# A change to a kernel

A Trainium2 kernel in Tile for eight cores. Each change is traced through the code before it is run; then its result is given, and at the end why.

## The inputs

From the reference program:

~~~python
D_MODEL = 2048
BATCH = 1
SEQ = 512
DEPTH = 1
MIX_W = D_MODEL
POOL_W = MIX_W // 4
POOL_WINDOWS = (2, 4, 8, 16)
POOL_GROUP = POOL_W // len(POOL_WINDOWS)
GLA_W = MIX_W // 4
GLA_HEADS = 4
GLA_DV = GLA_W // GLA_HEADS
GLA_DK = GLA_DV // 2
GLA_RANK = 16
GLA_GATE_NORM = 16.0
GLA_CHUNK = 64
NSA_W = MIX_W // 2
NSA_HEAD_DIM = 64
NSA_HEADS = NSA_W // NSA_HEAD_DIM
NSA_GROUPS = 4
NSA_KV_W = NSA_GROUPS * NSA_HEAD_DIM
CMP_BLOCK = 32
CMP_STRIDE = 16
CMP_HIDDEN = 256
SLC_BLOCK = 64
N_SELECT = 16
WINDOW = 512
NSA_QBLOCK = 32
FORCE_BONUS = 100.0
FFN_HIDDEN = -(-8 * D_MODEL // (3 * 256)) * 256
EPS = 1e-6
IN_SIZES = (
    POOL_W,
    GLA_HEADS * GLA_DK,
    GLA_HEADS * GLA_DK,
    GLA_W,
    GLA_W,
    GLA_RANK,
    NSA_W,
    NSA_KV_W, NSA_KV_W,
    NSA_KV_W, NSA_KV_W,
    NSA_KV_W, NSA_KV_W,
    NSA_HEADS * 3,
)
IN_W = sum(IN_SIZES)
kernel_name = 'hybrid_pool_gla_nsa_block'
_drawn_inputs = setup_float32
def setup_float32(seed: int = 0) -> dict:
    key = jax.random.key(0)
    ks = jax.random.split(key, 20)
    f32 = jnp.float32
    nrm = lambda k, shape, scale: jax.random.normal(k, shape, f32) * scale
    L, D = DEPTH, D_MODEL
    return {
        'x': nrm(ks[0], (BATCH, SEQ, D), 1.0),
        'c': nrm(ks[1], (BATCH, D), 1.0),
        'norm_mix_gain': 1.0 + nrm(ks[2], (L, D), 0.05),
        'norm_ffn_gain': 1.0 + nrm(ks[3], (L, D), 0.05),
        'w_mod': nrm(ks[4], (L, D, 6 * D), 0.5 * D ** -0.5),
        'b_mod': nrm(ks[5], (L, 6 * D), 0.02),
        'w_in': nrm(ks[6], (L, D, IN_W), D ** -0.5),
        'w_out': nrm(ks[7], (L, MIX_W, D), MIX_W ** -0.5),
        'pool_w': nrm(ks[8], (L, len(POOL_WINDOWS), POOL_GROUP, POOL_GROUP), POOL_GROUP ** -0.5),
        'pool_scale': 1.0 + nrm(ks[9], (L, POOL_W), 0.1),
        'gla_w_gk_up': nrm(ks[10], (L, GLA_RANK, GLA_HEADS * GLA_DK), GLA_RANK ** -0.5),
        'gla_b_gk': nrm(ks[11], (L, GLA_HEADS * GLA_DK), 0.02),
        'gla_norm_gain': 1.0 + nrm(ks[12], (L, GLA_DV), 0.05),
        'nsa_q_gain': 1.0 + nrm(ks[13], (L, NSA_HEAD_DIM), 0.05),
        'nsa_k_gain': 1.0 + nrm(ks[14], (L, 3, NSA_HEAD_DIM), 0.05),
        'nsa_cmp_pos': nrm(ks[15], (L, 2, CMP_BLOCK, NSA_HEAD_DIM), 0.02),
        'nsa_cmp_w1': nrm(ks[16], (L, 2, CMP_BLOCK * NSA_HEAD_DIM, CMP_HIDDEN), (CMP_BLOCK * NSA_HEAD_DIM) ** -0.5),
        'nsa_cmp_w2': nrm(ks[17], (L, 2, CMP_HIDDEN, NSA_HEAD_DIM), CMP_HIDDEN ** -0.5),
        'w_ffn_in': nrm(ks[18], (L, D, 2 * FFN_HIDDEN), D ** -0.5),
        'w_ffn_out': nrm(ks[19], (L, FFN_HIDDEN, D), FFN_HIDDEN ** -0.5),
    }
def setup_float32(seed=0):
    import zlib
    import numpy as np
    out = dict(_drawn_inputs(seed))
    spreads = {}
    factors = {'norm_mix_gain': 4.135,
     'norm_ffn_gain': 3.877,
     'pool_scale': 4.072,
     'gla_w_gk_up': 3.573,
     'gla_b_gk': 38.889,
     'gla_norm_gain': 8.0,
     'nsa_q_gain': 8.0,
     'nsa_k_gain': 8.0,
     'nsa_cmp_pos': 34.26}
    for name, (base, spread) in spreads.items():
        noise = np.random.default_rng([zlib.crc32(name.encode()), seed]).standard_normal(out[name].shape)
        drawn = base * np.exp(spread * noise) if base else spread * noise
        out[name] = jnp.asarray(drawn.astype(out[name].dtype))
    for name, factor in factors.items():
        out[name] = (out[name] * factor).astype(out[name].dtype)
    return out
def setup_inputs():
    return {k: jnp.asarray(v).astype(jnp.bfloat16) for k, v in setup_float32(0).items()}
~~~

## The kernel

This version passes the check below.

~~~python
from contextlib import ExitStack
import ml_dtypes
import numpy as np
import concourse.bass as bass
import concourse.tile as tile
from concourse import mybir
BF = mybir.dt.bfloat16
F32 = mybir.dt.float32
ACT = mybir.ActivationFunctionType
ALU = mybir.AluOpType
AX = mybir.AxisListType
GROUPS = [list(range(8))]
NEG = -30000.0
EPS = 1e-6
ds = bass.ds
def input_shard_spec():
    ab = ("core_a", "core_b")
    all8 = ("core_a", "core_b", "hbm")
    return {
        "norm_mix_gain": (None, all8),
        "norm_ffn_gain": (None, all8),
        "w_out": (None, None, all8),
        "pool_w": (None, ab, None, "hbm"),
        "pool_scale": (None, all8),
        "gla_w_gk_up": (None, None, ab),
        "gla_b_gk": (None, ab),
        "gla_norm_gain": (None, "hbm"),
        "w_ffn_out": (None, all8, None),
    }
def _tables():
    q = np.arange(128)
    ident = np.eye(128)
    mask_q = np.where(q[None, :] > q[:, None], NEG, 0.0)
    mask_k = mask_q.T.copy()
    blk = np.kron(np.eye(2), np.ones((64, 64)))
    j = np.arange(64)
    gmask = np.tile(np.where(j[:, None] <= j[None, :], 1.0, 0.0), (2, 1))
    t = np.arange(512)
    n = np.arange(32)
    bad = (t[:, None] < 16 * n[None, :] + 31) | (n[None, :] == 31)
    cm = np.where(bad, NEG, 0.0)
    cmask_q = cm.reshape(4, 128, 32).transpose(1, 0, 2).reshape(128, 128)
    cmask_k = np.zeros((128, 512))
    cmask_k[:32] = cm.T
    shared = np.concatenate([ident, mask_q, mask_k, blk, gmask, cmask_q, cmask_k], axis=1)
    krow = np.zeros((5, 544))
    krow[0] = 1.0
    krow[1, 32:] = krow[3, 32:] = 16 * (t // 16)
    krow[2, 32:] = krow[4, 32:] = t % 16
    krow[1, :32] = krow[3, :32] = 16 * n + 16
    krow[2, :32] = krow[4, :32] = 15
    krow = np.concatenate([krow, krow[:, 32:]], axis=1)
    qrow = np.zeros((8, 5, 3, 2, 512))
    for c in range(8):
        for h in range(2):
            s = np.float32(2.0 ** (-8.0 * (2 * c + h + 1) / 16))
            hi = np.float32(ml_dtypes.bfloat16(s))
            lo = np.float32(ml_dtypes.bfloat16(s - hi))
            qrow[c, 1:3, :, h] = hi
            qrow[c, 3:5, :, h] = lo
    band = np.zeros((4, 512, 512))
    for g, w in enumerate((2, 4, 8, 16)):
        for tt in range(512):
            lo_ = max(tt + 1 - w, 0)
            band[g, lo_ : tt + 1, tt] = 1.0 / (tt + 1 - lo_)
            band[g, tt, tt] -= 1.0
    bb = np.zeros((8, 128, 3, 128))
    for c in range(8):
        b = band[c // 2]
        bb[c, :, 0] = b[0:128, 0:128]
        bb[c, :, 1] = b[128:256, 128:256]
        bb[c, :, 2] = b[128:256, 256:384]
    bf = lambda a: a.astype(ml_dtypes.bfloat16)
    return bf(shared), bf(krow), bf(qrow.reshape(8, 5, 3072)), bf(bb.reshape(8, 128, 384))
def kernel(tc, ins, outs):
    with ExitStack() as ctx:
        _body(ctx, tc, tc.nc, ins, outs[0])
def _body(ctx, tc, nc, ins, out):
    sb_sh, sb_kr, sb_qr, sb_bb = _tables()
    t_sh = nc.inline_tensor(sb_sh, name="t_shared")
    t_kr = nc.inline_tensor(sb_kr, name="t_krow")
    t_qr = nc.inline_tensor(sb_qr, name="t_qrow")
    t_bb = nc.inline_tensor(sb_bb, name="t_band")
    nc.scalar.preload_act_table_set("natural_log_exp_and_others")
    pid = nc.partition_id()
    grp = pid // 2
    par = pid % 2
    act = nc.scalar.activation
    V = nc.vector
    G = nc.gpsimd
    PE = nc.tensor
    def sync_dep(later, earlier):
        tc.add_manual_dep(
            later.ins,
            earlier.ins.name,
            mybir.DependencyInfo(mybir.DependencyClass.Sync, mybir.DependencyReason.DATA),
            reason="issue order",
        )
    def after(later, earlier):
        tc.add_manual_dep(
            later.ins,
            earlier.ins.name,
            mybir.DependencyInfo(mybir.DependencyClass.NoSync, mybir.DependencyReason.SCHED_ONLY),
            reason="issue order",
        )
    persist = ctx.enter_context(tc.sbuf_pool(name="persist", bufs=1))
    psp = ctx.enter_context(tc.psum_pool(name="psp", bufs=3))
    psg = ctx.enter_context(tc.psum_pool(name="psg", bufs=2))
    pss = ctx.enter_context(tc.psum_pool(name="pss", bufs=3))
    def psP(shape=(128, 512), dtype=F32):
        return psp.tile(list(shape), dtype, tag="pp", name="pp")
    def psG(shape=(128, 512), dtype=F32):
        return psg.tile(list(shape), dtype, tag="pg", name="pg")
    def psS(shape=(128, 512), dtype=F32):
        return pss.tile(list(shape), dtype, tag="ps", name="ps")
    P = lambda shape, dt, name: persist.tile(shape, dt, name=name)
    shared = P([128, 1216], BF, "shared")
    ident = shared[:, 0:128]
    mask_q = shared[:, 128:256]
    mask_k = shared[:, 256:384]
    blk1 = shared[:, 384:512]
    gmask = shared[:, 512:576]
    cmask_q = shared[:, 576:704]
    cmask_k = shared[0:32, 704:1216]
    eps_t = P([128, 1], F32, "eps_t")
    one_t = P([128, 1], F32, "one_t")
    ones_bf = P([128, 128], BF, "ones_bf")
    ones8 = P([8, 128], F32, "ones8")
    id32 = P([128, 128], F32, "id32")
    wout = P([128, 8, 2, 256], BF, "wout")
    xown = P([128, 2, 512], BF, "xown")
    x1 = P([128, 2, 512], F32, "x1")
    modv = P([128, 8], F32, "modv")
    shf_t = P([128, 16], BF, "shf_t")
    mixG = P([128, 512], BF, "mixG")
    mixN = [P([128, 256], BF, f"mixN{t}") for t in range(2)]
    mallG = P([128, 8, 512], BF, "mallG")
    mallN = [P([128, 8, 256], BF, f"mallN{t}") for t in range(2)]
    y = [P([128, 2, 256], BF, f"y{t}") for t in range(2)]
    yall = [P([128, 8, 2, 256], BF, f"yall{t}") for t in range(2)]
    ssr = [P([1, 256], F32, f"ssr{t}") for t in range(2)]
    ssg = [P([8, 256], F32, f"ssg{t}") for t in range(2)]
    gat = P([64, 8, 128], F32, "gat")
    gatA = gat[0:4]
    gatS = gat[32:34]
    row = P([64, 128], F32, "row")
    rowA = row[0:4]
    rowS = row[32:34]
    prm = P([128, 16], F32, "prm")
    big = ctx.enter_context(tc.sbuf_pool(name="big", bufs=1))
    wmB = [big.tile([128, 16, 256], BF, name=f"wmB{j}", offset=8192 * j) for j in range(4)]
    right = ExitStack()
    keep = ctx.enter_context(tc.sbuf_pool(name="keep", bufs=1, side="right"))
    proj = right.enter_context(tc.sbuf_pool(name="proj", bufs=1, side="right"))
    hT = proj.tile([128, 16, 512], BF, name="hT")
    wD = proj.tile([128, 16, 592], BF, name="wD")
    wT = proj.tile([128, 16, 390], BF, name="wT")
    wmA = keep.tile([128, 2, 16, 256], BF, name="wmA", tag="wma")
    c1_stack = ExitStack()
    c1 = c1_stack.enter_context(
        tc.collective(
            replica_groups=GROUPS,
            shared_outs=[gatA, gatS, mallG[:]] + [m[:] for m in mallN + yall + ssg],
            sems=9,
        )
    )
    sem_it = iter(c1.sems)
    def send(dst, src, pattern):
        sem = next(sem_it)
        inc = c1.remote_dma_broadcast_einops(dst, src, remote_sem=sem, repeat=pattern)
        return lambda: c1.wait_inc(sem, inc, acquire=[dst])
    ep = persist
    x_sb = [big.tile([128, 2048], BF, name=f"x_sb{i}", offset=4096 * i) for i in range(4)]
    cc = ep.tile([128, 16], BF, name="cc")
    brow = ep.tile([8, 256], BF, name="brow")
    bcol = ep.tile([128, 2, 8], F32, name="bcol")
    sqj = [big.tile([128, 2048], BF, name=f"sqj{i}", offset=16384 + 4096 * i) for i in range(2)]
    ssx = ep.tile([128, 8], F32, name="ssx")
    modA = ep.tile([128, 8, 4], F32, name="modA")
    modc = ep.tile([128, 4], F32, name="modc")
    cs = ep.tile([128, 16], F32, name="cs")
    ct = ep.tile([128, 16], F32, name="ct")
    csb = P([128, 16], BF, "csb")
    xo = proj.tile([128, 4, 256], BF, name="xo")
    bmod = ins["b_mod"].rearrange("o (j d) -> (o j) d", j=6)
    nc.scalar.dma_start(brow[0:6, :], bmod[:, ds(pid * 256, 256)])
    nc.scalar.dma_start(brow[6:7, :], ins["norm_mix_gain"][:, :])
    nc.scalar.dma_start(brow[7:8, :], ins["norm_ffn_gain"][:, :])
    nc.sync.dma_start(cc[:], ins["c"].rearrange("o (p k) -> (o p) k", p=128))
    wmod = ins["w_mod"][0].rearrange("(p k) (j d) -> p k j d", p=128, j=6)
    for j in range(2):
        nc.sync.dma_start(wmA[:, j], wmod[:, :, j, ds(pid * 256, 256)])
    for i in range(4):
        nc.sync.dma_start(x_sb[i][:], ins["x"][0, i * 128 : (i + 1) * 128, :])
    G.dma_start(shared[:], t_sh[:, :])
    raw = keep.tile([128, 8], BF, name="raw")
    cw2 = keep.tile([128, 2, 2, 64], BF, name="cw2")
    gkup = keep.tile([128, 2, 64], BF, name="gkup")
    pw = keep.tile([128, 64], BF, name="pw")
    band = keep.tile([128, 3, 128], BF, name="band")
    posr = keep.tile([16, 2, 128], BF, name="posr")
    pcol = lambda ap: ap.rearrange("o d -> d o")
    for r in range(2):
        G.dma_start(gkup[64:80, r, :], ins["gla_w_gk_up"][0])
        G.dma_start(raw[64 * r : 64 * r + 64, 3:4], pcol(ins["gla_b_gk"][:, :]))
    G.dma_start(band[:], t_bb.rearrange("c p (a b) -> c p a b", a=3)[ds(pid, 1)].rearrange("o p a b -> (o p) a b"))
    G.dma_start(pw[:], ins["pool_w"][0, 0])
    G.dma_start(raw[0:64, 4:5], pcol(ins["gla_norm_gain"][:, :]))
    G.memset(raw[64:128, 2:3], 0.0)
    V.memset(prm[0:64, 8:9], 0.125)
    V.memset(prm[64:128, 8:9], 1.0)
    V.memset(prm[0:64, 9:10], 1.0 / 16)
    V.memset(prm[64:128, 9:10], -1.0 / 16)
    V.memset(eps_t[:], EPS)
    V.memset(one_t[:], 1.0)
    V.memset(ones_bf[:], 1.0)
    V.memset(ones8[:], 1.0)
    V.tensor_copy(id32[:], ident)
    def log_sigmoid(dst, src, tmp):
        act(tmp, src, ACT.Abs)
        act(tmp, tmp, ACT.Exp, scale=-1.0)
        act(tmp, tmp, ACT.Ln, bias=one_t[0 : tmp.shape[0], :])
        V.scalar_tensor_tensor(dst, src, 0.0, tmp, op0=ALU.min, op1=ALU.subtract)
    log_sigmoid(cs[:], cc[:], ct[:])
    act(cs[:], cs[:], ACT.Exp)
    V.tensor_mul(csb[:], cs[:], cc[:])
    pb0 = psG((128, 2, 8), BF)
    for h in range(2):
        PE.transpose(pb0[:, h, :], brow[:, h * 128 : h * 128 + 128], ident[0:8, 0:8])
    V.tensor_copy(bcol[:], pb0[:])
    pA = psG((128, 4))
    for j in range(2):
        for h in range(2):
            for k in range(16):
                PE.matmul(pA[:, 2 * j + h : 2 * j + h + 1], lhsT=wmA[:, j, k, h * 128 : h * 128 + 128], rhs=csb[:, k : k + 1], start=(k == 0), stop=(k == 15))
    V.tensor_tensor(modc.rearrange("p (j h) -> p j h", j=2), pA.rearrange("p (j h) -> p j h", j=2), bcol[:, :, 0:2].rearrange("p h j -> p j h"), op=ALU.add)
    V.scalar_tensor_tensor(modc[:, 2:4], modc[:, 2:4], 1.0, bcol[:, :, 6], op0=ALU.add, op1=ALU.mult)
    pr0 = psG((128, 128))
    PE.transpose(pr0[0:4, :], modc[:], id32[:])
    rowA_w = V.tensor_copy(rowA, pr0[0:4, :])
    got_a = send(gatA, rowA, "R q p -> S q R p")
    trig_a = c1.last_trigger
    after(G.tensor_copy(prm[:, 3:4], raw[:, 3:4]), trig_a)
    got_a()
    after(G.dma_start(raw[64:128, 4:5], pcol(ins["pool_scale"][:, :])), trig_a)
    for r in range(2):
        after(G.dma_start(raw[64 * r : 64 * r + 64, 1:2], pcol(ins["nsa_k_gain"][0, r + 1 : r + 2, :])), trig_a)
        after(G.dma_start(raw[64 * r : 64 * r + 64, 0:1], pcol(ins["nsa_q_gain"][:, :])), trig_a)
    after(G.dma_start(raw[0:64, 2:3], pcol(ins["nsa_k_gain"][0, 0:1, :])), trig_a)
    after(G.dma_start(posr[:], ins["nsa_cmp_pos"][0].rearrange("v (j a) d -> j v (a d)", a=2)), trig_a)
    for kv in range(2):
        after(G.dma_start(cw2[:, kv], ins["nsa_cmp_w2"][0, kv].rearrange("(j p) h -> p j h", p=128)), trig_a)
    G.tensor_copy(prm[:, 0:5], raw[:, 0:5])
    G.tensor_scalar(prm[:, 0:1], prm[:, 0:1], 0.125, None, op0=ALU.mult)
    def x_scale(i):
        act(sqj[i % 2][:], x_sb[i][:], ACT.Square, accum_out=ssx[:, i : i + 1])
        act(ssx[:, 4 + i : 5 + i], ssx[:, i : i + 1], ACT.Ln, scale=1.0 / 2048, bias=eps_t[:])
        act(ssx[:, 4 + i : 5 + i], ssx[:, 4 + i : 5 + i], ACT.Exp, scale=-0.5)
        V.tensor_scalar(x_sb[i][:], x_sb[i][:], ssx[:, 4 + i : 5 + i], None, op0=ALU.mult)
    def x_turn(i):
        for hf in range(2):
            pt = (psS if hf else psP)((128, 8, 128), BF)
            for k in range(8):
                kk = hf * 8 + k
                PE.transpose(pt[:, k, :], x_sb[i][:, kk * 128 : (kk + 1) * 128], ident)
            dst = hT[:, hf * 8 : hf * 8 + 8, i * 128 : (i + 1) * 128]
            if hf == 0 or i < 2:
                V.tensor_copy(dst, pt[:])
            else:
                act(dst, pt[:], ACT.Copy)
    def x_modulate(t):
        for k in range(16):
            r, h = k // 2, k % 2
            v = hT[:, k, 256 * t : 256 * t + 256]
            if k % 5 in (1, 3):
                act(v, v, ACT.Identity, scale=modA[:, r, 2 + h : 3 + h], bias=modA[:, r, h : h + 1])
            else:
                V.tensor_scalar(v, v, modA[:, r, 2 + h : 3 + h], modA[:, r, h : h + 1], op0=ALU.mult, op1=ALU.add)
    x_scale(0)
    x_turn(0)
    x_scale(1)
    x_turn(1)
    x_scale(2)
    x_scale(3)
    pm = psG((128, 8, 4))
    for r in range(8):
        PE.transpose(pm[:, r, :], gatA[:, r, :], id32[0:4, 0:4])
    V.tensor_copy(modA[:], pm[:])
    x_modulate(0)
    x_turn(2)
    x_turn(3)
    x_modulate(1)
    after(G.tensor_copy(prm[:, 0:3], raw[:, 0:3]), trig_a)
    after(G.tensor_copy(prm[:, 4:5], raw[:, 4:5]), trig_a)
    G.tensor_scalar(prm[:, 0:1], prm[:, 0:1], 0.125, None, op0=ALU.mult)
    win = ins["w_in"][0].rearrange("(k p) n -> p k n", p=128)
    def wcol(dst, off, w, eng=nc.sync):
        return eng.dma_start(dst, win[:, :, ds(off, w)])
    held = wcol(wD[:, :, 512:576], 1536 + pid * 64, 64)
    sync_dep(held, rowA_w)
    nc.sync.dma_start(wD[:, :, 576:592], win[:, :, 2048:2064])
    wcol(wD[:, :, 384:448], 512 + grp * 64, 64)
    wcol(wD[:, :, 448:512], 768 + grp * 64, 64)
    wcol(wD[:, :, 256:320], 3088 + grp * 64, 64)
    wcol(wD[:, :, 320:384], 3344 + grp * 64, 64)
    wcol(wD[:, :, 128:192], 3600 + grp * 64, 64)
    wcol(wD[:, :, 192:256], 4112 + grp * 64, 64)
    wcol(wD[:, :, 0:128], 2064 + pid * 128, 128)
    wcol(wT[:, :, 134:198], 1024 + pid * 64, 64)
    wcol(wT[:, :, 198:262], 1088 + grp * 128 - par * 64, 64)
    wcol(wT[:, :, 262:390], grp * 128, 128)
    wcol(wT[:, :, 0:64], 3856 + grp * 64, 64)
    wcol(wT[:, :, 64:128], 4368 + grp * 64, 64)
    wcol(wT[:, :, 128:134], 4624 + pid * 6, 6)
    cw1 = keep.tile([128, 2, 16, 256], BF, name="cw1", tag="wma")
    for kv in range(2):
        nc.sync.dma_start(cw1[:, kv], ins["nsa_cmp_w1"][0, kv].rearrange("(j p) h -> p j h", p=128))
    for j in range(4):
        nc.sync.dma_start(wmB[j][:], wmod[:, :, j + 2, ds(pid * 256, 256)])
    wo = ins["w_out"][0]
    nc.sync.dma_start(wout[:, :, 0, :], wo[1024:2048].rearrange("(r p) n -> p r n", p=128))
    nc.sync.dma_start(wout[0:64, :, 1, :], wo[512:1024].rearrange("(r p) n -> p r n", p=64))
    nc.sync.dma_start(wout[64:128, :, 1, :], wo[0:512].rearrange("(r p) n -> p r n", p=64))
    bmB = bcol
    wk = ExitStack()
    wp = wk.enter_context(tc.sbuf_pool(name="wp", bufs=1))
    W = lambda shape, dt, name, **kw: wp.tile(shape, dt, name=name, **kw)
    kaug = W([69, 1056], BF, "kaug")
    qaug = W([69, 3, 2, 512], BF, "qaug")
    after(G.dma_start(kaug[64:69, :], t_kr[:, :]), trig_a)
    after(G.dma_start(qaug[64:69], t_qr.rearrange("c r (b h t) -> c r b h t", b=3, h=2)[ds(pid, 1)].rearrange("o r b h t -> (o r) b h t")), trig_a)
    def proj_d(c0, w, halves=1):
        p = psP()
        n = 512 // halves
        for t in range(halves):
            for k in range(16):
                PE.matmul(p[0:w, n * t : n * t + n], lhsT=wD[:, k, c0 : c0 + w], rhs=hT[:, k, n * t : n * t + n], start=(k == 0), stop=(k == 15))
        return p
    pgl = proj_d(512, 80, 2)
    lowT = W([128, 512], BF, "lowT", tag="lt")
    glr = big.tile([64, 512], F32, name="glr", offset=40448)
    V.tensor_copy(lowT[64:80, :], pgl[64:80, :])
    V.tensor_copy(glr[:], pgl[0:64, :])
    pz = psG()
    PE.matmul(pz[:], lhsT=gkup[64:80].rearrange("p a b -> p (a b)"), rhs=lowT[64:80, :], start=True, stop=True)
    zz = W([128, 512], F32, "zz")
    ftmp = big.tile([128, 512], F32, name="ftmp", offset=42496)
    gsl = big.tile([64, 512], F32, name="gsl", offset=38400)
    V.tensor_scalar(zz[:], pz[:], prm[:, 3:4], None, op0=ALU.add)
    log_sigmoid(zz[:], zz[:], ftmp[:])
    pqk = proj_d(384, 128)
    vkv = W([128, 4, 2, 65], BF, "vkv")
    gvu = W([128, 4, 256], BF, "gvu")
    gatesr = W([128, 4, 6], F32, "gatesr")
    G.memset(vkv[:, :, :, 64:65], 1.0)
    rst = W([128, 512], BF, "rst")
    G.memset(rst[:], 1.0)
    G.memset(rst.rearrange("p (c t) -> p c t", t=64)[:, :, 0:1], 0.0)
    bcs = big.tile([128, 512], F32, name="bcs", offset=32768)
    V.tensor_tensor_scan(bcs[:], rst[:], zz[:], 0.0, op0=ALU.mult, op1=ALU.add)
    bv = bcs.rearrange("p (c t) -> p c t", t=64)
    dif = zz.rearrange("p (c t) -> p c t", t=64)
    V.tensor_tensor(dif, bv, bv[:, :, 31:32].to_broadcast([128, 8, 64]), op=ALU.subtract)
    V.tensor_scalar(zz[:], zz[:], 1280.0, -1280.0, op0=ALU.min, op1=ALU.max)
    act(zz[:], zz[:], ACT.Exp, scale=prm[:, 9:10])
    qk = W([128, 512], BF, "qk")
    V.scalar_tensor_tensor(qk[:], pqk[:], prm[:, 8:9], zz[:], op0=ALU.mult, op1=ALU.mult)
    kt0 = W([64, 512], BF, "kt0")
    V.tensor_copy(kt0[:], qk[64:128, :])
    alp = W([64, 8], F32, "alp")
    V.tensor_tensor(alp[:, 0:7], bv[0:64, 0:7, 63], bv[0:64, 0:7, 31], op=ALU.subtract)
    V.tensor_tensor(alp[:, 0:7], alp[:, 0:7], bv[0:64, 1:8, 31], op=ALU.add)
    act(alp[:, 0:7], alp[:, 0:7], ACT.Exp, scale=1.0 / 16)
    qh = W([64, 7, 64], BF, "qh")
    V.tensor_tensor(qh[:], qk[0:64, 64:512].rearrange("p (c t) -> p c t", t=64), alp[:, 0:7].unsqueeze(2).to_broadcast([64, 7, 64]), op=ALU.mult)
    def head_norm(p):
        sq = W([128, 512], BF, "sqo", bufs=2)
        act(sq[:], p[:], ACT.Square)
        p2 = psS()
        PE.matmul(p2[:], lhsT=blk1, rhs=sq[:], start=True, stop=True)
        r = W([128, 512], F32, "rr", bufs=2)
        act(r[:], p2[:], ACT.Ln, scale=1.0 / 64, bias=eps_t[:])
        act(r[:], r[:], ACT.Exp, scale=-0.5)
        return r
    pc = proj_d(256, 128)
    ppos = psS((128, 2, 16), BF)
    for kv in range(2):
        PE.transpose(ppos[:, kv, :], posr[:, kv, :], ident[0:16, 0:16])
    posT = W([128, 2, 16], BF, "posT")
    V.tensor_copy(posT[:], ppos[:])
    bks = []
    for kv in range(2):
        sl = slice(64 * kv, 64 * kv + 64)
        two = W([128, 512], BF, "two", bufs=2)
        V.memset(two[64:128, 511:512], 0.0)
        act(two[0:64, :], pc[sl, :], ACT.Copy)
        V.tensor_copy(two[64:128, 0:511], pc[sl, 1:512])
        bk = W([128, 16, 31], BF, "bk", bufs=2)
        tv = two.rearrange("p (n j r) -> p r j n", j=8, r=2)[:, 0]
        for hf in range(2):
            V.tensor_tensor(bk[:, 8 * hf : 8 * hf + 8, :], tv[:, :, hf : hf + 31], posT[:, kv, 8 * hf : 8 * hf + 8].unsqueeze(2).to_broadcast([128, 8, 31]), op=ALU.add)
        bks.append(bk)
    pk = proj_d(128, 128)
    r = head_norm(pk)
    for b in range(2):
        sl = slice(64 * b, 64 * b + 64)
        V.scalar_tensor_tensor(kaug[0:64, 32 + 512 * b : 544 + 512 * b], pk[sl, :], prm[sl, 1:2], r[sl, :], op0=ALU.mult, op1=ALU.mult)
    pq = proj_d(0, 128)
    r = head_norm(pq)
    for h in range(2):
        sl = slice(64 * h, 64 * h + 64)
        V.scalar_tensor_tensor(qaug[0:64, 0, h, :], pq[sl, :], prm[sl, 0:1], r[sl, :], op0=ALU.mult, op1=ALU.mult)
        for b in (1, 2):
            G.tensor_copy(qaug[0:64, b, h, :], qaug[0:64, 0, h, :])
    G.dma_start(xo[:], ins["x"][0].rearrange("(i p) d -> p i d", p=128)[:, :, ds(pid * 256, 256)])
    def tok(i):
        p = psP()
        for k in range(16):
            PE.matmul(p[:, 0:390], lhsT=hT[:, k, i * 128 : (i + 1) * 128], rhs=wT[:, k, :], start=(k == 0), stop=(k == 15))
        act(vkv[:, i, :, 0:64], p[:, 0:128].rearrange("p (b d) -> p b d", b=2), ACT.Copy)
        V.tensor_copy(gatesr[:, i, :], p[:, 128:134])
        V.tensor_copy(gvu[:, i, :], p[:, 134:390])
    def mod_b(js):
        pB = psG((128, 4))
        for n, j in enumerate(js):
            for h in range(2):
                for k in range(16):
                    PE.matmul(pB[:, 2 * n + h : 2 * n + h + 1], lhsT=wmB[j][:, k, h * 128 : h * 128 + 128], rhs=csb[:, k : k + 1], start=(k == 0), stop=(k == 15))
        j = js[0]
        V.tensor_tensor(modv[:, 2 * j : 2 * j + 4].rearrange("p (j h) -> p j h", j=2), pB.rearrange("p (j h) -> p j h", j=2), bmB[:, :, 2 + j : 4 + j].rearrange("p h j -> p j h"), op=ALU.add)
    mx = W([128, 2, 3, 2, 2], BF, "mx")
    PT = [{}, {}]
    def pass1(t, b):
        q0 = 256 * t
        if b == 0:
            s = psS((128, 2, 2, 32))
            for h in range(2):
                for i in range(2):
                    qs = qaug[:, 0, h, q0 + 128 * i : q0 + 128 * i + 128]
                    PE.matmul(s[:, h, i, :], lhsT=qs, rhs=kaug[:, 0:32], start=True, stop=False)
                    PE.matmul(s[:, h, i, :], lhsT=ident, rhs=cmask_q[:, (2 * t + i) * 32 : (2 * t + i) * 32 + 32], start=False, stop=True)
            mf = W([128, 2, 2], F32, "mf", bufs=2)
            V.tensor_reduce(mf[:], s[:], axis=AX.X, op=ALU.max)
            V.tensor_scalar(mx[:, t, 0], mf[:], -15000.0, -1.0, op0=ALU.max, op1=ALU.mult)
        else:
            k0 = 32 + 512 * (b - 1)
            for h in range(2):
                for i in range(2):
                    n = 128 * (2 * t + i + 1)
                    s = psS()
                    qs = qaug[:, b, h, q0 + 128 * i : q0 + 128 * i + 128]
                    PE.matmul(s[:, 0:n], lhsT=qs, rhs=kaug[:, k0 : k0 + n], start=True, stop=False)
                    PE.matmul(s[:, n - 128 : n], lhsT=ident, rhs=mask_q, start=False, stop=True)
                    V.tensor_reduce(mx[:, t, b, h, i : i + 1], s[:, 0:n], axis=AX.X, op=ALU.max, negate=True)
    def mrow(t, b):
        q0 = 256 * t
        pmx = psS((128, 2, 2, 128))
        for h in range(2):
            for i in range(2):
                PE.matmul(pmx[64:65, h, i, :], lhsT=mx[:, t, b, h, i : i + 1], rhs=ident, start=True, stop=True)
        act(qaug[64:65, b, :, q0 : q0 + 256], pmx[64:65].rearrange("p h i q -> p h (i q)"), ACT.Copy)
    def pass2(t, b):
        q0 = 256 * t
        if b == 0:
            s = psP((128, 2, 256))
            for h in range(2):
                PE.matmul(s[0:32, h, :], lhsT=kaug[:, 0:32], rhs=qaug[:, 0, h, q0 : q0 + 256], start=True, stop=False)
                PE.matmul(s[0:32, h, :], lhsT=ident[0:32, 0:32], rhs=cmask_k[:, q0 : q0 + 256], start=False, stop=True)
            pp = L([32, 2, 256], BF, "ppc", bufs=2)
            act(pp[:], s[0:32], ACT.Exp)
            PT[t][0] = pp
            return
        k0 = 32 + 512 * (b - 1)
        for h in range(2):
            for g in range(t + 1):
                s = psP()
                c0 = 0
                for k in (2 * g, 2 * g + 1):
                    lo = max(128 * k, q0)
                    n = q0 + 256 - lo
                    diag = 128 * k >= q0
                    PE.matmul(s[:, c0 : c0 + n], lhsT=kaug[:, k0 + 128 * k : k0 + 128 * k + 128], rhs=qaug[:, b, h, lo : lo + n], start=True, stop=not diag)
                    if diag:
                        PE.matmul(s[:, c0 : c0 + 128], lhsT=ident, rhs=mask_k, start=False, stop=True)
                    PT[t][b, h, k] = (c0, lo)
                    c0 += n
                pp = L([128, c0], BF, f"pp{t}{b}{h}{g}")
                act(pp[:], s[:, 0:c0], ACT.Exp)
                for k in (2 * g, 2 * g + 1):
                    PT[t][b, h, k] = (pp, *PT[t][b, h, k])
    def pv(i):
        t = i // 2
        q0 = 256 * t
        o = psS((128, 6, 65))
        for h in range(2):
            PE.matmul(o[:, 3 * h, :], lhsT=PT[t][0][:, h, i * 128 - q0 : i * 128 - q0 + 128], rhs=vcmp[:], start=True, stop=True)
            for b in (1, 2):
                for k in range(i + 1):
                    pp, c0, lo = PT[t][b, h, k]
                    c = c0 + i * 128 - lo
                    PE.matmul(o[:, 3 * h + b, :], lhsT=pp[:, c : c + 128], rhs=vkv[:, k, b - 1, :], start=(k == 0), stop=(k == i))
        dn = L([128, 6], F32, "dn", bufs=2)
        V.tensor_scalar(dn[:], o[:, :, 64], 1e-30, None, op0=ALU.max)
        V.reciprocal(dn[:], dn[:])
        V.tensor_mul(dn[:], dn[:], gates[:, i, :])
        ob = L([128, 6, 64], F32, "ob", bufs=2)
        V.tensor_tensor(ob[:], o[:, :, 0:64], dn[:].unsqueeze(2).to_broadcast([128, 6, 64]), op=ALU.mult)
        obv = ob.rearrange("p (h b) d -> p h b d", b=3)
        on = L([128, 2, 64], F32, "on", bufs=2)
        onb = L([128, 2, 64], BF, "onb", bufs=4)
        V.tensor_add(on[:], obv[:, :, 0, :], obv[:, :, 1, :])
        V.tensor_add(onb[:], on[:], obv[:, :, 2, :])
        return onb
    def turn(i, onb):
        t = i // 2
        pt = psG((128, 128), BF)
        PE.transpose(pt[:], onb.rearrange("p h d -> p (h d)"), ident)
        act(mixN[t][:, (i % 2) * 128 : (i % 2) * 128 + 128], pt[:], ACT.Copy)
    def send_n(t):
        return send(mallN[t][:], mixN[t][:], "R p f -> S p R f")
    R = [None, None]
    po_t = {}
    sqs = {}
    def out_shared(t):
        q0 = 256 * t
        p = po_t[t] = [(psS if t else psP)((128, 256)) for _ in range(2)]
        for m in range(2):
            for r_ in range(8):
                PE.matmul(p[m][:], lhsT=wout[:, r_, 1, m * 128 : m * 128 + 128], rhs=mallG[:, r_, q0 : q0 + 256], start=(r_ == 0), stop=False)
    def out_own(t):
        q0 = 256 * t
        p = po_t[t]
        sq = L([128, 2, 256], BF, "sqy", bufs=2)
        for m in range(2):
            for r_ in range(8):
                PE.matmul(p[m][:], lhsT=wout[:, r_, 0, m * 128 : m * 128 + 128], rhs=mallN[t][:, r_, :], start=False, stop=(r_ == 7))
            V.scalar_tensor_tensor(x1[:, m, q0 : q0 + 256], p[m][:], modv[:, m : m + 1], xown[:, m, q0 : q0 + 256], op0=ALU.mult, op1=ALU.add)
            V.tensor_scalar(y[t][:, m, :], x1[:, m, q0 : q0 + 256], modv[:, 4 + m : 5 + m], None, op0=ALU.mult)
            act(sq[:, m, :], x1[:, m, q0 : q0 + 256], ACT.Square)
        sqs[t] = sq
        return send(yall[t].rearrange("p r a q -> p r (a q)"), y[t].rearrange("p a q -> p (a q)"), "R p f -> S p R f")
    def row_sums(t):
        p2 = psG((128, 256))
        for m in range(2):
            PE.matmul(p2[0:1, :], lhsT=ones_bf[:, 0:1], rhs=sqs[t][:, m, :], start=(m == 0), stop=(m == 1))
        act(ssr[t][:], p2[0:1, :], ACT.Copy)
        return send(ssg[t][:], ssr[t][:], "R o f -> S (R o) f")
    def rstd(t):
        pR = psG((128, 256))
        PE.matmul(pR[:], lhsT=ones8[:], rhs=ssg[t][:], start=True, stop=True)
        R[t] = lw.tile([128, 256], F32, name=f"R{t}")
        act(R[t][:], pR[:], ACT.Ln, scale=1.0 / 2048, bias=eps_t[:])
        act(R[t][:], R[t][:], ACT.Exp, scale=-0.5)
    tok(0)
    ptk = psG((128, 4, 64), BF)
    for i in range(4):
        PE.transpose(ptk[:, i, :], kt0[:, i * 128 : (i + 1) * 128], ident[0:64, 0:64])
    ktm = W([128, 4, 64], BF, "ktm")
    V.tensor_copy(ktm[:], ptk[:])
    pa = psG((128, 4, 64))
    for c in range(8):
        b0 = 64 * (c % 2)
        PE.matmul(pa[b0 : b0 + 64, c // 2, :], lhsT=kt0[:, c * 64 : c * 64 + 64], rhs=qk[0:64, c * 64 : c * 64 + 64], start=True, stop=True)
    at = W([128, 4, 128], BF, "at")
    G.memset(at[:], 0.0)
    for r_ in range(2):
        sl = slice(64 * r_, 64 * r_ + 64)
        V.tensor_tensor(at[sl, :, sl], pa[sl], gmask[sl].unsqueeze(1).to_broadcast([64, 4, 64]), op=ALU.mult)
    tok(1)
    mod_b((0, 1))
    pass1(0, 1)
    pass1(0, 2)
    tok(2)
    ph = psS((128, 4, 32))
    for kv in range(2):
        for hf in range(2):
            for j in range(16):
                PE.matmul(ph[:, kv * 2 + hf, 0:31], lhsT=cw1[:, kv, j, hf * 128 : hf * 128 + 128], rhs=bks[kv][:, j, :], start=(j == 0), stop=(j == 15))
    hid = W([128, 4, 32], F32, "hid")
    htmp = W([128, 4, 32], F32, "htmp")
    hls = W([128, 4, 32], F32, "hls")
    hsb = W([128, 4, 32], BF, "hsb")
    c31 = slice(0, 31)
    V.tensor_copy(hid[:, :, c31], ph[:, :, c31])
    log_sigmoid(hls[:, :, c31], hid[:, :, c31], htmp[:, :, c31])
    act(hls[:, :, c31], hls[:, :, c31], ACT.Exp)
    V.tensor_mul(hsb[:, :, c31], hls[:, :, c31], hid[:, :, c31])
    mrow(0, 1)
    mrow(0, 2)
    pass1(1, 1)
    tok(3)
    pt = psS((128, 2, 512), BF)
    for i in range(4):
        for a in range(2):
            PE.transpose(pt[:, a, i * 128 : (i + 1) * 128], xo[:, i, a * 128 : (a + 1) * 128], ident)
    V.tensor_copy(xown[:], pt[:])
    right.close()
    lw = ctx.enter_context(tc.sbuf_pool(name="lw", bufs=1, side="right", reuse_waits="tile"))
    att = ExitStack()
    lp = att.enter_context(tc.sbuf_pool(name="att", bufs=1, side="right", reuse_waits="tile"))
    L = lambda shape, dt, name, **kw: lp.tile(shape, dt, name=name, **kw)
    mod_b((2, 3))
    V.scalar_tensor_tensor(modv[:, 4:6], modv[:, 4:6], 1.0, bmB[:, :, 7], op0=ALU.add, op1=ALU.mult)
    pr1 = psG((128, 128))
    PE.transpose(pr1[32:34, :], modv[:, 2:4], id32[:])
    V.tensor_copy(rowS, pr1[32:34, :])
    wf1 = {}
    f1 = ins["w_ffn_in"][0].rearrange("(k p) n -> p k n", p=128)
    def load_f1(js):
        for j in js:
            wf1[j] = big.tile([128, 4, 1408], BF, name=f"wf1_{j}", offset=11264 * j)
            ks = slice(4 * j, 4 * j + 4)
            nc.sync.dma_start(wf1[j][:, :, 0:640], f1[:, ks, ds(pid * 704 + 64, 640)])
            nc.sync.dma_start(wf1[j][:, :, 640:704], f1[:, ks, ds(pid * 704, 64)])
            nc.sync.dma_start(wf1[j][:, :, 704:1408], f1[:, ks, ds(pid * 704 + 5632, 704)])
    load_f1((0, 1))
    def w1(m, k, g):
        c0 = 640 if m == 5 else (0, 768)[g] + 128 * m
        return wf1[k // 4][:, k % 4, c0 : c0 + 128]
    wf2 = lw.tile([128, 6, 2048], BF, name="wf2")
    f2 = ins["w_ffn_out"][0]
    nc.sync.dma_start(wf2[:, 0:5, :], f2[64:704].rearrange("(k p) n -> p k n", p=128))
    nc.sync.dma_start(wf2[0:64, 5, :], f2[0:64])
    pass2(0, 1)
    pass2(0, 2)
    pass1(1, 2)
    pkv = psS((128, 2, 64))
    for kv in range(2):
        for hf in range(2):
            PE.matmul(pkv[0:31, kv, :], lhsT=hsb[:, kv * 2 + hf, c31], rhs=cw2[:, kv, hf, :], start=(hf == 0), stop=(hf == 1))
    vcmp = W([32, 65], BF, "vcmp")
    kcn = W([32, 64], BF, "kcn")
    ssc = W([32, 2], F32, "ssc")
    G.memset(vcmp[:], 0.0)
    G.memset(kcn[:], 0.0)
    V.tensor_copy(vcmp[0:31, 0:64], pkv[0:31, 1, :])
    G.memset(vcmp[:, 64:65], 1.0)
    act(htmp[0:31, 0:2, :].rearrange("p a b -> p (a b)"), pkv[0:31, 0, :], ACT.Square, accum_out=ssc[0:31, 0:1])
    act(ssc[0:31, 1:2], ssc[0:31, 0:1], ACT.Ln, scale=1.0 / 64, bias=eps_t[0:31, :])
    act(ssc[0:31, 1:2], ssc[0:31, 1:2], ACT.Exp, scale=-0.5)
    V.tensor_scalar(kcn[0:31, :], pkv[0:31, 0, :], ssc[0:31, 1:2], None, op0=ALU.mult)
    pu = [psG((128, 4, 128)) for _ in range(2)]
    for c in range(8):
        b0 = 64 * (c % 2)
        PE.matmul(pu[c % 2][0:64, c // 2, :], lhsT=ktm[b0 : b0 + 64, c // 2, :], rhs=gvu[b0 : b0 + 64, c // 2, 0:128], start=True, stop=True)
    wst = big.tile([64, 7, 128], F32, name="wst", offset=34816)
    wsb = W([64, 7, 128], BF, "wsb")
    for c in range(7):
        u = pu[c % 2][0:64, c // 2, :]
        if c == 0:
            V.tensor_copy(wst[:, 0, :], u)
        else:
            V.scalar_tensor_tensor(wst[:, c, :], wst[:, c - 1, :], alp[:, c - 1 : c], u, op0=ALU.mult, op1=ALU.add)
        G.tensor_copy(wsb[:, c, :], wst[:, c, :])
    ptc = psS((128, 32), BF)
    PE.transpose(ptc[0:64, :], kcn[:], ident[0:32, 0:32])
    V.tensor_scalar(kaug[0:64, 0:32], ptc[0:64, :], prm[0:64, 2:3], None, op0=ALU.mult)
    mrow(1, 1)
    mrow(1, 2)
    pass1(0, 0)
    pass1(1, 0)
    pass2(1, 1)
    pass2(1, 2)
    log_sigmoid(gsl[:], glr[:], ftmp[0:64, :])
    act(gsl[:], gsl[:], ACT.Exp)
    G.tensor_mul(gsl[:], gsl[:], glr[:])
    po = psG()
    for i in range(4):
        PE.matmul(po[:, i * 128 : i * 128 + 128], lhsT=gvu[:, i, 0:128], rhs=at[:, i, :], start=True, stop=False)
        for c in (2 * i, 2 * i + 1):
            if c:
                PE.matmul(po[:, c * 64 : c * 64 + 64], lhsT=wsb[:, c - 1, :], rhs=qh[:, c - 1, :], start=False, stop=(c % 2 == 1))
    sqo = W([128, 512], BF, "sqo", bufs=2)
    act(sqo[:], po[:], ACT.Square)
    prr = psG()
    PE.matmul(prr[:], lhsT=ones_bf[:], rhs=sqo[:], start=True, stop=True)
    rr = W([128, 512], F32, "rr", bufs=2)
    act(rr[0:64, :], prr[0:64, :], ACT.Ln, scale=1.0 / 128, bias=eps_t[0:64, :])
    act(rr[0:64, :], rr[0:64, :], ACT.Exp, scale=-0.5)
    G.tensor_mul(gsl[:], gsl[:], rr[0:64, :])
    V.scalar_tensor_tensor(mixG[0:64, :], po[0:64, :], prm[0:64, 4:5], gsl[:], op0=ALU.mult, op1=ALU.mult)
    pd = psG((128, 4, 128))
    for j in range(4):
        PE.matmul(pd[:, j, :], lhsT=gvu[:, j, 128:256], rhs=band[:, 0 if j == 0 else 1, :], start=True, stop=(j == 0))
        if j:
            PE.matmul(pd[:, j, :], lhsT=gvu[:, j - 1, 128:256], rhs=band[:, 2, :], start=False, stop=True)
    dT = W([128, 512], BF, "dT", tag="lt")
    act(dT[:], pd.rearrange("p a b -> p (a b)"), ACT.Copy)
    py = psG()
    PE.matmul(py[64:128, :], lhsT=pw[:], rhs=dT[:], start=True, stop=True)
    V.tensor_scalar(mixG[64:128, :], py[64:128, :], prm[64:128, 4:5], None, op0=ALU.mult)
    load_f1((2, 3))
    mrow(0, 0)
    mrow(1, 0)
    send_s = send(gatS, rowS, "R q p -> S q R p")
    send_g = send(mallG[:], mixG[:], "R p f -> S p R f")
    gates = W([128, 4, 6], F32, "gates")
    gtmp = W([128, 4, 6], F32, "gtmp")
    log_sigmoid(gates[:], gatesr[:], gtmp[:])
    act(gates[:], gates[:], ACT.Exp)
    for h in range(2):
        V.memset(gates[0:31, 0, 3 * h : 3 * h + 1], 0.0)
    pass2(0, 0)
    pass2(1, 0)
    o0 = pv(0)
    o1 = pv(1)
    o2 = pv(2)
    turn(0, o0)
    turn(1, o1)
    wn0 = send_n(0)
    o3 = pv(3)
    turn(2, o2)
    turn(3, o3)
    wn1 = send_n(1)
    send_s()
    send_g()
    out_shared(0)
    out_shared(1)
    pm2 = psG((128, 8, 2))
    for r_ in range(8):
        PE.transpose(pm2[:, r_, :], gatS[:, r_, :], id32[32:34, 32:34])
    V.tensor_copy(shf_t.rearrange("p (r h) -> p r h", h=2), pm2[:])
    wn0()
    wy0 = out_own(0)
    wn1()
    wy1 = out_own(1)
    ws0 = row_sums(0)
    ws1 = row_sums(1)
    att.close()
    wk.close()
    fp = ctx.enter_context(tc.sbuf_pool(name="fp", bufs=1, reuse_waits="tile"))
    fr = ctx.enter_context(tc.sbuf_pool(name="fr", bufs=1, side="right", reuse_waits="tile"))
    F = lambda shape, dt, name, **kw: fp.tile(shape, dt, name=name, **kw)
    pbias = psG((128, 12))
    bias = F([128, 12], F32, "bias")
    for m in range(6):
        for g in range(2 if m < 5 else 1):
            for k in range(16):
                PE.matmul(pbias[:, 2 * m + g : 2 * m + g + 1], lhsT=w1(m, k, g), rhs=shf_t[:, k : k + 1], start=(k == 0), stop=(k == 15))
    V.tensor_copy(bias[:, 0:11], pbias[:, 0:11])
    x1t = F([128, 4, 256], F32, "x1t")
    gfB = F([128, 256], F32, "gfB")
    gfx = F([128, 2, 128], F32, "gfx")
    for a in range(2):
        V.tensor_copy(gfx[:, a, :], modv[:, 6 + a : 7 + a].to_broadcast([128, 128]))
    pgf = psG((128, 256))
    for a in range(2):
        PE.matmul(pgf[:, a * 128 : a * 128 + 128], lhsT=gfx[:, a, :], rhs=id32[:], start=True, stop=True)
    V.tensor_copy(gfB[:], pgf[:])
    rs = [fr.tile([128, 8, 256], BF, name=f"rs{i}") for i in range(4)]
    fin = [F([128, 256], BF, f"fin{i}") for i in range(4)]
    fall = [F([128, 8, 256], BF, f"fall{i}") for i in range(4)]
    part = [mallG.rearrange("p r f -> p (r f)")[:, 2048 * i : 2048 * i + 2048] for i in range(2)]
    part += [m.rearrange("p r f -> p (r f)") for m in mallN]
    hh = [F([128, 6, 256], BF, f"hh{t}") for t in range(2)]
    def ffn_in(t):
        for m in range(6):
            tg = F([128, 2, 256], F32, "tg", bufs=2)
            p = psP((128, 2, 256))
            if m < 5:
                for g in range(2):
                    for k in range(16):
                        PE.matmul(p[:, g, :], lhsT=w1(m, k, g), rhs=yall[t][:, k // 2, k % 2, :], start=(k == 0), stop=(k == 15))
                V.tensor_tensor(tg[:], p[:], R[t][:].unsqueeze(1).to_broadcast([128, 2, 256]), op=ALU.mult)
                act(tg[:, 0, :], tg[:, 0, :], ACT.Silu, bias=bias[:, 2 * m : 2 * m + 1])
                V.scalar_tensor_tensor(hh[t][:, m, :], tg[:, 1, :], bias[:, 2 * m + 1 : 2 * m + 2], tg[:, 0, :], op0=ALU.add, op1=ALU.mult)
            else:
                for k in range(16):
                    PE.matmul(p[:, 0, :], lhsT=w1(m, k, 0), rhs=yall[t][:, k // 2, k % 2, :], start=(k == 0), stop=(k == 15))
                V.tensor_tensor(tg[:, 0, :], p[:, 0, :], R[t][:], op=ALU.mult)
                act(tg[0:64, 1, :], tg[64:128, 0, :], ACT.Identity, bias=bias[64:128, 10:11])
                act(tg[0:64, 0, :], tg[0:64, 0, :], ACT.Silu, bias=bias[0:64, 10:11])
                V.tensor_mul(hh[t][0:64, 5, :], tg[0:64, 0, :], tg[0:64, 1, :])
    def ffn_out(i):
        t, j = i // 2, i % 2
        for a in range(4):
            p = psP()
            for k in range(6):
                kp = 128 if k < 5 else 64
                PE.matmul(p[:], lhsT=hh[t][0:kp, k, j * 128 : j * 128 + 128], rhs=wf2[0:kp, k, a * 512 : a * 512 + 512], start=(k == 0), stop=(k == 5))
            if a % 2:
                act(part[i][:, a * 512 : a * 512 + 512], p[:], ACT.Copy)
            else:
                V.tensor_copy(part[i][:, a * 512 : a * 512 + 512], p[:])
    def resid(i):
        for a in range(2):
            px = psG((128, 128))
            PE.transpose(px[:], x1[:, a, i * 128 : i * 128 + 128], id32[:])
            V.tensor_copy(x1t[:, i, a * 128 : a * 128 + 128], px[:])
    c2 = None
    def open_tail():
        nonlocal c2
        c2 = ctx.enter_context(
            tc.collective(
                replica_groups=GROUPS,
                shared_outs=[a[:] for a in rs + fall],
                sems=8,
                stream="tail",
            )
        )
    def scatter(i):
        inc = c2.remote_dma_broadcast_einops(rs[i][:], part[i].rearrange("p (s d) -> p s d", s=8), remote_sem=c2.sems[i], rearrange="R p S d -> S p R d")
        c2.wait_inc(c2.sems[i], inc, acquire=[rs[i][:]])
        p = psG((128, 256))
        for r_ in range(8):
            PE.matmul(p[:], lhsT=ident, rhs=rs[i][:, r_, :], start=(r_ == 0), stop=(r_ == 7))
        tmp = F([128, 256], F32, "ftm", bufs=2)
        V.tensor_mul(tmp[:], p[:], gfB[:])
        V.tensor_add(fin[i][:], tmp[:], x1t[:, i, :])
    def collect(i):
        inc = c2.remote_dma_broadcast_einops(fall[i][:], fin[i][:], remote_sem=c2.sems[4 + i], repeat="R p d -> S p R d")
        c2.wait_inc(c2.sems[4 + i], inc, acquire=[fall[i][:]])
        nc.sync.dma_start(out[0, i * 128 : (i + 1) * 128, :], fall[i].rearrange("p r d -> p (r d)"))
    for i in range(4):
        resid(i)
    wy0()
    ws0()
    rstd(0)
    ffn_in(0)
    wy1()
    ws1()
    c1_stack.close()
    open_tail()
    rstd(1)
    ffn_out(0)
    scatter(0)
    ffn_out(1)
    scatter(1)
    ffn_in(1)
    collect(0)
    collect(1)
    ffn_out(2)
    scatter(2)
    ffn_out(3)
    scatter(3)
    collect(2)
    collect(3)
~~~

## The check

Each version is built for the chip and then run in the instruction-level simulator with its race detector on. The run must end, and the outputs must be finite and agree with the reference within bounds. A version can fail by a data race, a semaphore race, a deadlock, NaN or inf, wrong values, a read of memory that it has not written, or a refusal by the build. The simulator fills memory that was never written with NaN and refuses most reads of bytes that still belong to an earlier tile. Tile gives a tile its slot at its first write; tiles of one tag take their slots in the order in which the code first writes them, while other ready work may be reordered; a deadlock over slots is found when the kernel is built. The race detector takes semaphore waits and drains, with what follows from them, as order. Queue order serves between TensorE's matmuls and transposes, except in the row-tile case below; on another engine it does not order a compute instruction's write after an earlier compute instruction's read, whatever the distance. It also counts as data races, when nothing orders them, two engines on one PSUM bank and 32-partition quadrant, reads included; two matmuls from different row tiles of one tiling mode into one bank and quadrant; and two Pool instructions in which different Q7 cores both read or both write the same 16 partitions, the cores being counted from each operand's start partition. A wait on an engine's compute instruction covers its earlier compute instructions. Most reads of SBUF or PSUM bytes last written under another tensor's name are refused, padding included.

## Change 1, to the kernel above

~~~diff
--- before.py
+++ after.py
@@ -206,7 +206,7 @@
     G.dma_start(band[:], t_bb.rearrange("c p (a b) -> c p a b", a=3)[ds(pid, 1)].rearrange("o p a b -> (o p) a b"))
     G.dma_start(pw[:], ins["pool_w"][0, 0])
     G.dma_start(raw[0:64, 4:5], pcol(ins["gla_norm_gain"][:, :]))
-    G.memset(raw[64:128, 2:3], 0.0)
+    V.memset(prm[64:128, 2:3], 0.0)
     V.memset(prm[0:64, 8:9], 0.125)
     V.memset(prm[64:128, 8:9], 1.0)
     V.memset(prm[0:64, 9:10], 1.0 / 16)
@@ -290,7 +290,8 @@
     x_turn(2)
     x_turn(3)
     x_modulate(1)
-    after(G.tensor_copy(prm[:, 0:3], raw[:, 0:3]), trig_a)
+    after(G.tensor_copy(prm[:, 0:2], raw[:, 0:2]), trig_a)
+    after(G.tensor_copy(prm[0:64, 2:3], raw[0:64, 2:3]), trig_a)
     after(G.tensor_copy(prm[:, 4:5], raw[:, 4:5]), trig_a)
     G.tensor_scalar(prm[:, 0:1], prm[:, 0:1], 0.125, None, op0=ALU.mult)
     win = ins["w_in"][0].rearrange("(k p) n -> p k n", p=128)
@@ -298,7 +299,7 @@
         return eng.dma_start(dst, win[:, :, ds(off, w)])
     held = wcol(wD[:, :, 512:576], 1536 + pid * 64, 64)
     sync_dep(held, rowA_w)
-    nc.sync.dma_start(wD[:, :, 576:592], win[:, :, 2048:2064])
+    sync_dep(nc.sync.dma_start(wD[:, :, 576:592], win[:, :, 2048:2064]), trig_a)
     wcol(wD[:, :, 384:448], 512 + grp * 64, 64)
     wcol(wD[:, :, 448:512], 768 + grp * 64, 64)
     wcol(wD[:, :, 256:320], 3088 + grp * 64, 64)
~~~

### Trace

1. Hunks, in the diff's order.
 - Hunk 1: `G.memset(raw[64:128, 2:3], 0.0)` goes. `V.memset(prm[64:128, 2:3], 0.0)` comes. Buffers: `raw` ([128, 8] BF, pool `keep`), `prm` ([128, 16] F32, pool `persist`).
 - Hunk 2: after `x_modulate(1)`, the copy of columns 0:3 becomes two copies, `[:, 0:2]` and `[0:64, 2:3]`, both Pool, each with a NoSync edge to `trig_a`.
 - Hunk 3: the DMA into `wD[:, :, 576:592]` on the sync queue gains a Sync edge from `trig_a`.
 - No PSUM, pool tag or collective semaphore number changes.

2. Hunk 1, the new memset's legality. Output is 64 partitions from 64, one fp32 element, in SBUF, on the Vector engine. Its neighbours write `prm[0:64, 8:9]` and `prm[64:128, 8:9]`, other columns. The operand is legal. Later Pool writes of `prm` column 2 overlap it; both are traced accesses of one tile, so Tile gives the WAW semaphore.

3. Hunk 1, the removed write. Who now writes `raw`, by column?
 - Column 0: loop `r` = 0, 1 writes rows 0:64 and 64:128 from `nsa_q_gain`.
 - Column 1: the same loop, from `nsa_k_gain`, rows 0:64 and 64:128.
 - Column 2: `after(G.dma_start(raw[0:64, 2:3], ...nsa_k_gain[0, 0:1, :]), trig_a)`, rows 0:64 only.
 - Column 3: `gla_b_gk`, both halves.
 - Column 4: `gla_norm_gain` rows 0:64 and `pool_scale` rows 64:128.
 So `raw[64:128, 2]` has no writer anywhere in the new version. The removed memset was the only one.

4. Who reads `raw[64:128, 2]`? Readers of `raw` in order:
 - `after(G.tensor_copy(prm[:, 3:4], raw[:, 3:4]), trig_a)`: column 3, written.
 - `G.tensor_copy(prm[:, 0:5], raw[:, 0:5])`, directly after the `cw2` loads and before `x_scale` is defined: columns 0 to 4, all 128 partitions. This line is outside all three hunks and stands unchanged. It takes `raw[64:128, 2:3]`, which is 64 elements of two bytes at byte offset 4 of each row of `raw`.
 - The two new copies and `prm[:, 4:5]`, later.
 Hunk 2 narrows only the later duplicate, so the early wide copy still reads the 64 unwritten elements. The copy is unconditional and no schedule supplies a writer. This read fails on every run, on every core.

5. Does the value travel? The early copy puts the fill value in `prm[64:128, 2]`, overwriting the new memset's zero, because it comes later in program order on the same bytes. The new `prm[0:64, 2:3]` copy does not restore it. Uses of column 2: `V.tensor_scalar(kaug[0:64, 0:32], ptc[0:64, :], prm[0:64, 2:3], ...)` only, rows 0:64. Outputs would therefore stay clean; the fault is the read itself, not a polluted result.

6. Hunk 2. Are the two copies covered and legal? `raw[:, 0:2]` is fully written by the four gain DMAs, and `raw[0:64, 2:3]` by its own DMA; Tile orders both. Pool cores: both operands of the second start at partition 0, so cores 0 to 3 serve 0:64 as they do in the wide copy. The following `G.tensor_scalar(prm[:, 0:1], ...)` reads column 0 freshly recopied, so q gain is scaled by 0.125 once, not twice. Column 2 rows 0:64 get the same value again. Nothing new fails here.

7. Hunk 3. Can the edge close a cycle? `trig_a` comes from `send(gatA, rowA, ...)`, whose source is `rowA_w`, which follows `pA`, which needs `wmA`, `cc` and `brow`. The `wmA` and `cc` loads are issued on the sync queue before `held`, and `held` already waits for `rowA_w`. The trigger needs none of the `wD` loads. The sync queue therefore holds at this DMA until the trigger, and then moves on: `pgl` (`proj_d(512, 80, 2)`) reads columns 512:592 later. No cycle appears. How the builder attaches a semaphore to a trigger is not in the printed lines.

8. Weighing. The certain fault is the unchanged wide `G.tensor_copy(prm[:, 0:5], raw[:, 0:5])` reading `raw[64:128, 2:3]` with its only writer removed. It is met early, before the projections. The simulator's NaN fill could make the same event show as a NaN on the way, a second label for one cause. The new Sync edge is the lesser risk. The forecast is a read of never written memory.

Verdict before the run: it reads memory that it has not written, or goes out of bounds (chance of passing: 4 in 100).

### Result

The version read memory that it had not written, or went out of bounds.

~~~text
concourse.bass_interp.WorkerFailure: Worker process crashed during simulation: 1 (exit code 1), 2 (exit code 1), 3 (exit code 1), 4 (exit code 1), 5 (exit code 1), 7 (exit code 1)
Worker 1 raised RuntimeError: Attempt to read data for sbuf tensor raw_189 (id: 58) accessed memory that's partially uninitialized
(The other workers' errors are in this exception's `raised`, and on stderr.)
~~~

## Trying a fix

Step 4 found this fault. Worker 1's `raw_189` (id 58) is the tile `raw`, and "partially uninitialized" fits `raw[64:128, 2:3]` inside `raw[:, 0:5]`. The repair narrows that early copy to written elements, keeping the new zero in `prm`.

~~~diff
--- before.py
+++ after.py
@@ -251,5 +251,7 @@
     for kv in range(2):
         after(G.dma_start(cw2[:, kv], ins["nsa_cmp_w2"][0, kv].rearrange("(j p) h -> p j h", p=128)), trig_a)
-    G.tensor_copy(prm[:, 0:5], raw[:, 0:5])
+    G.tensor_copy(prm[:, 0:2], raw[:, 0:2])
+    G.tensor_copy(prm[0:64, 2:3], raw[0:64, 2:3])
+    G.tensor_copy(prm[:, 3:5], raw[:, 3:5])
     G.tensor_scalar(prm[:, 0:1], prm[:, 0:1], 0.125, None, op0=ALU.mult)
     def x_scale(i):
~~~

Three copies cover every written element of `raw` columns 0 to 4 and leave out the 64 that have no writer. All operands start at partition 0, so each Q7 core keeps its own partitions. `prm[64:128, 2:3]` keeps the Vector zero and has no later reader. Two added Pool instructions need no space. The remaining risk is the Sync edge from `trig_a`, which the early crash may have hidden; a pass is likely. Chance of passing: 83 in 100.

The patched version was refused by the build.

~~~text
(Matmult: I-1049)Source Kernel "test_kernel:timed_kernel"File "kernel.py",line 608 [INTERNAL_ERROR] [NCC_IBIR151] PSUM partition on transpose matrix multiplication outputs must be 0, got partition 32 instead! - Please open a support ticket at https:/issues/new. You may also be able to obtain more information using the 'XLA_IR_DEBUG' and 'XLA_HLO_DEBUG' environment variables.
~~~

### A second try, on top of the first

This run does not report `raw`; a refusal by the build now shows. Error NCC_IBIR151, at "line 608", says a transpose output in PSUM must start at partition 0 and found 32. One printed transpose matches: `PE.transpose(pr1[32:34, :], modv[:, 2:4], id32[:])`. The other transposes write `pb0`, `pr0[0:4]`, `pt`, `pm`, `ppos`, `ptk`, `ptc[0:64]`, `px` and `pm2`, all from partition 0. Neither change 1 nor the first patch touches this line, and no line of the change is seen to set it off. A repair can turn `modv` at partition 0 and still fill `rowS`, rows 32 to 33, which the broadcast sends. The Vector copy out of PSUM can move the two rows, as `V.tensor_copy(kt0[:], qk[64:128, :])` moves 64.

~~~diff
--- before.py
+++ after.py
@@ -606,6 +606,6 @@
     V.scalar_tensor_tensor(modv[:, 4:6], modv[:, 4:6], 1.0, bmB[:, :, 7], op0=ALU.add, op1=ALU.mult)
     pr1 = psG((128, 128))
-    PE.transpose(pr1[32:34, :], modv[:, 2:4], id32[:])
-    V.tensor_copy(rowS, pr1[32:34, :])
+    PE.transpose(pr1[0:2, :], modv[:, 2:4], id32[:])
+    V.tensor_copy(rowS, pr1[0:2, :])
     wf1 = {}
     f1 = ins["w_ffn_in"][0].rearrange("(k p) n -> p k n", p=128)
~~~

The transpose has the form of the accepted `pr0[0:4, :]` one, with two rows instead of four. The copy reads partitions 0 to 1 and writes 32 to 33, both legal quadrant starts, so `rowS` and `gatS` hold the same values and Tile follows the same two tiles. No space or count changes. The remaining risk is another refusal behind this one, or the Sync edge from `trig_a`. Chance of passing: 80 in 100.

The patched version passed the check.

The run confirms that the two patches together pass with all three hunks of change 1 in place, the Sync edge from `trig_a` included. No hunk was tested alone, and nothing was run on a chip. The first patch cures the read and gives up nothing of the change. The second satisfies the build's rule for the output of a transpose; `rowS` keeps its rows and values, and no order is added.

## Why change 1 failed

The rule comes from the check and the message: most reads of unwritten memory, a copy's like this one among them, are refused, whether or not an output depends on them. Before the change, the removed memset protected the wide copy.

The second rule is as the build's message puts it for this float32 transpose: its output in PSUM must start at partition 0. The kernel above and the version with change 1 hold the same transpose into `pr1[32:34, :]`. The first is stated to pass, and the second was run in the simulator. The printed runs do not show why the refusal appeared only after the first patch. They show that it was gone once the output started at partition 0 and the Vector copy carried the two rows to 32 and 33.

On a chip the stale bytes would land in `prm[64:128, 2]`. The only printed use of that column is `prm[0:64, 2:3]`, so by the code the outputs would be unharmed by that read. Not run.

The trace in hindsight. The forecast was right, by the true cause. Steps 3 and 4 decided it: the column-by-column list of writers, then the wide copy found outside the hunks. Step 5's finding that column 2 is used only on rows 0:64 holds in the code.

Two details are off, and neither bears on the forecast. Step 2 speaks of later Pool writes that overlap the new memset; only the wide copy does, since the `prm[0:64, 2:3]` copy touches other rows. Step 7 says that `pA` needs `brow`; its matmuls need only `wmA` and `csb`, and `brow` enters after them, through `bcol`, where `modc` is formed. `rowA_w` still depends on all three loads, so the finding of no cycle stands.

Step 7 also left the builder's handling of the Sync edge from `trig_a` to unprinted lines. The patched version keeps that edge and passed, so the edge builds and closes no cycle; how the builder attaches the semaphore is still not shown. Step 8's doubt between NaN and a refused read is settled by the first message: the read was refused. The trace named no second fault, and the refused transpose lies outside the diff.

To carry over. When a change removes an initialising write and narrows one read of the same bytes, list every remaining read of that tile, those outside the diff included, and check each against the writers still there.
